# A change to a kernel

A Trainium2 kernel in raw Bass. Each change is traced through the code before it is run; then its result is given, and at the end why.

## The inputs

From the reference program:

~~~python
D_MODEL = 1024
BATCH = 1
SEQ = 1024
DEPTH = 1
N_META = 16
DN_HEAD_DIM = 128
DN_HEADS = D_MODEL // DN_HEAD_DIM
DN_KEY_DIM = DN_HEADS * DN_HEAD_DIM
DN_VAL_DIM = DN_HEADS * DN_HEAD_DIM
QKV_DIM = 2 * DN_KEY_DIM + DN_VAL_DIM
DN_CONV = 4
CHUNK = 64
LEAD_PAD = (-N_META) % CHUNK
POOL_GROUPS = 4
POOL_WINDOWS = (2, 4, 8, 16)
POOL_GROUP_DIM = D_MODEL // 8
POOL_WIDTH = POOL_GROUPS * POOL_GROUP_DIM
POOL_OUT_GROUP = D_MODEL // POOL_GROUPS
N_BRANCHES = 2
SPLIT_SIZES = (QKV_DIM, DN_VAL_DIM, DN_HEADS, DN_HEADS, POOL_WIDTH, N_BRANCHES * D_MODEL)
IN_DIM = QKV_DIM + DN_VAL_DIM + 2 * DN_HEADS + POOL_WIDTH + N_BRANCHES * D_MODEL
D_FF = 256 * ((8 * D_MODEL // 3 + 255) // 256)
FFN_CONV = 3
NORM_EPS = 1e-6
kernel_name = 'hybrid_gdn_pool_meta_block'
_drawn_inputs = setup_inputs
def setup_inputs(seed: int = 0) -> dict:
    key = jax.random.key(seed)
    ks = jax.random.split(key, 16)
    f32 = jnp.float32
    def normal(k, shape, scale):
        return jax.random.normal(k, shape, f32) * scale
    x = normal(ks[0], (BATCH, SEQ, D_MODEL), 1.0)
    meta_tokens = normal(ks[1], (N_META, D_MODEL), 1.0)
    norm_mix = 1.0 + normal(ks[2], (DEPTH, D_MODEL), 0.02)
    w_in = normal(ks[3], (DEPTH, D_MODEL, IN_DIM), D_MODEL ** -0.5)
    conv_qkv = normal(ks[4], (DEPTH, DN_CONV, QKV_DIM), DN_CONV ** -0.5)
    a_log = jnp.log(jax.random.uniform(ks[5], (DEPTH, DN_HEADS), f32, 1.0, 16.0))
    dt = jnp.exp(jax.random.uniform(ks[6], (DEPTH, DN_HEADS), f32, math.log(1e-3), math.log(1e-1)))
    dt_bias = dt + jnp.log(-jnp.expm1(-dt))
    head_norm = 1.0 + normal(ks[7], (DEPTH, DN_HEAD_DIM), 0.02)
    w_pool = normal(ks[8], (DEPTH, POOL_GROUPS, POOL_GROUP_DIM, POOL_OUT_GROUP), POOL_GROUP_DIM ** -0.5)
    pool_scale = 1.0 + normal(ks[9], (DEPTH, D_MODEL), 0.02)
    w_out = normal(ks[10], (DEPTH, D_MODEL, D_MODEL), D_MODEL ** -0.5)
    norm_ffn = 1.0 + normal(ks[11], (DEPTH, D_MODEL), 0.02)
    w_up = normal(ks[12], (DEPTH, D_MODEL, 2 * D_FF), D_MODEL ** -0.5)
    conv_ffn = normal(ks[13], (DEPTH, FFN_CONV, 2 * D_FF), FFN_CONV ** -0.5)
    w_down = normal(ks[14], (DEPTH, D_FF, D_MODEL), D_FF ** -0.5)
    norm_final = 1.0 + normal(ks[15], (D_MODEL,), 0.02)
    return {'x': x, 'meta_tokens': meta_tokens, 'norm_mix': norm_mix, 'w_in': w_in,
            'conv_qkv': conv_qkv, 'a_log': a_log, 'dt_bias': dt_bias, 'head_norm': head_norm,
            'w_pool': w_pool, 'pool_scale': pool_scale, 'w_out': w_out, 'norm_ffn': norm_ffn,
            'w_up': w_up, 'conv_ffn': conv_ffn, 'w_down': w_down, 'norm_final': norm_final}
def setup_inputs(seed=0):
    import zlib
    import numpy as np
    out = dict(_drawn_inputs(seed))
    spreads = {}
    factors = {'norm_mix': 3.842,
     'head_norm': 27.535,
     'pool_scale': 22.164,
     'norm_ffn': 15.14,
     'norm_final': 8.173}
    for name, (base, spread) in spreads.items():
        noise = np.random.default_rng([zlib.crc32(name.encode()), seed]).standard_normal(out[name].shape)
        drawn = base * np.exp(spread * noise) if base else spread * noise
        out[name] = __import__('jax').numpy.asarray(drawn.astype(out[name].dtype))
    for name, factor in factors.items():
        out[name] = (out[name] * factor).astype(out[name].dtype)
    return out
~~~

## The kernel

This version passes the check below. Parts that the changes do not touch are left out, as marked.

~~~python
from contextlib import ExitStack
import numpy as np
import concourse.bass as bass
from concourse import mybir
F32 = mybir.dt.float32
F32R = mybir.dt.float32r
ACT = mybir.ActivationFunctionType
ALU = mybir.AluOpType
AX_X = mybir.AxisListType.X
P = 128
D = 1024
SEQ = 1024
META = 16
KT = D // P
T = META + SEQ
HEADS = 8
CH = 128
# ... lines 18 to 20 left out
HALO = 2
# ... lines 22 to 54 left out
SLOTS = 3
# ... lines 56 to 77 left out
STEPS = ["P1", "TKN", "V", "TKB", "GROW", "KK", "TQ", "TKG", "O", "SU", "QK", "TQD", "OT"]
DOUBLING = []
# ... lines 80 to 82 left out
LAST_Y = DOUBLING[-1]
TOP_X = DOUBLING[-2]
HALF = CH // 2
SQ = CH // 4
assert LEVELS == [SQ // 2, SQ, HALF] and SQ == 32
PREP_STEPS = [s for s in STEPS if s not in REC and s not in DOUBLING]
FORM = {"TKN": ("kn", 0), "TKB": ("kb", 1), "TQ": ("qn", 0), "TKG": ("kg", 1), "TQD": ("qd", 0)}
PIECES = [(0, 3), (3, 6), (6, 8)]
FEATURE_HALVES = slice(0, KT // 2), slice(KT // 2, KT)
FILLS = {"P1": 2, "TKN": 0, "V": 1, "TKB": 0, "GROW": 1, "KK": 2, "TQ": 2, "TKG": 2, "O": 2, "SU": 2, "QK": 1,
         "TQD": 2, "OT": 3, "X0": 1, "Y0": 2, "X1": 1, "Y1": 1, "X2": 1, "Y2": 1}
assert sum(FILLS.values()) == 9 * len(PIECES) and FILLS["P1"] < len(PIECES)
FIRST_PLAN = ["TKN", ("pool", 0), "TKB", ("pool", 1), "GROW", ("pool", 2), ("pool", 3), "KK", ("pool", 4), "TQ",
# ... lines 96 to 114 left out
def pieces_after(name):
    first = sum(FILLS[s] for s in STEPS[:STEPS.index(name)])
    return range(first, first + FILLS[name])
def units_after(name):
    return [p // len(PIECES) for p in pieces_after(name) if p % len(PIECES) == len(PIECES) - 1]
def hybrid_block(nc, x, meta_tokens, norm_mix, w_in, conv_qkv, a_log, dt_bias, head_norm, w_pool,
                 pool_scale, w_out, norm_ffn, w_up, conv_ffn, w_down, norm_final, consts, out):
    with ExitStack() as ctx:
        def sem(name):
            return ctx.enter_context(nc.semaphore(name))
# ... lines 125 to 127 left out
        def at(name, shape, dt, offset=None):
# ... lines 129 to 174 left out
        names = ["knt", "qnt", "kbt", "nmx", "ex", "at_m"]
        live = ["qdt", "kgt", "kd", "vb", "qkm", "rr", "vv", "st", "ots"]
        (tk, form, knt, qnt, kbt, nmx, ex, at_m, bds, rrs, tth, blk, sol, upd, zs, gs, yl, qdt, kgt, kd, vb, qkm, rr,
         vv, st, ots) = plan(
            [("tk", [P, QKV_TILES, P], F32), ("form", [P, 2, HEADS, P], F32)]
            + [(n, [P, HEADS, P], F32) for n in names]
            + [("bds", [P, HEADS, SQ], F32), ("rrs", [P, HEADS, SQ], F32), ("tth", [HALF, HEADS, HALF], F32)]
# ... lines 182 to 186 left out
        xms = nmx[:, :, HALF:HALF + SQ]
        tts = nmx[:, :, HALF + SQ:P]
# ... lines 189 to 205 left out
        db = ctx.enter_context(nc.psum_tensor("db", [P, 4, 512], F32))
# ... lines 207 to 215 left out
        def square(p):
            return slice(SQ * p, SQ * (p + 1))
# ... lines 218 to 223 left out
        def first(n):
            return isinstance(n, int) and n == 0
        s_const = sem("s_const")
        s_zero = sem("s_zero")
# ... lines 228 to 272 left out
        s_ps = {n: sem(f"s_ps_{n}") for n in STEPS}
        s_ev = {n: sem(f"s_ev_{n}") for n in STEPS}
# ... lines 275 to 289 left out
        s_yg = sem("s_yg")
# ... lines 291 to 325 left out
        def heads(m, h):
            return m[:, h * HEADS // 2:(h + 1) * HEADS // 2, :]
        def dbank(name, h):
            return db[:, 2 * (STEPS.index(name) % 2) + h, :].rearrange("p (m c) -> p m c", m=HEADS // 2)
        def side(m):
            return slice(m % 2 * HALF, m % 2 * HALF + HALF)
        def tbank(b, n):
            return db[:, b, :].rearrange("p (k c) -> p k c", k=4)[:, :, 0:n]
        block = ctx.enter_context(nc.Block())
        @block.sync
        def _(sp):
            def load_w(n, src, i=0, per=3, wide=False):
                if n >= SLOTS:
                    sp.wait_ge(s_wlo, n - SLOTS + 1 + per * i)
                dst = w_raw[:, n % SLOTS, :]
                if not wide:
                    dst = dst.rearrange("p (k c) -> p k c", k=KT)
                sp.dma_start(dst, src).then_inc(s_w[n % SLOTS], 16)
            def cols(w, c0):
                return w[0, :, bass.ds(c0, P)].rearrange("(k p) c -> p k c", p=P)
# ... lines 346 to 377 left out
            def invert(c):
                sp.wait_ge(s_ev["KK"], 2 * c + 2)
                for p in range(P // SQ):
                    sp.dma_start(by_rows(blk_d)[square(p)], at_m[square(p), :, square(p)]).then_inc(s_bst, 16)
# ... lines 382 to 389 left out
            for j, c0 in enumerate((Z_COL, GA_COL, GB_COL)):
                load_w(W_ZG + j, cols(w_in, c0))
# ... lines 392 to 394 left out
            sp.wait_ge(s_zero, 4)
# ... lines 396 to 405 left out
            with sp.Fori(0, HEADS - 1) as i:
                for j, c0 in enumerate((Z_COL, GA_COL, GB_COL)):
                    load_w(W_ZG + 3 + j, cols(w_in, c0 + P + P * i), i)
# ... lines 409 to 417 left out
            def load_y(b, src, dst):
                o, w = OBLOCKS[b]
                sp.dma_start(dst[b % 2][:, :, :], src[:, o:o + w].rearrange("(k p) t -> p k t", p=P)
                             ).then_inc((s_ygin if dst is yg else s_yin)[b % 2], 16)
# ... lines 422 to 426 left out
            sp.wait_ge(s_ev["QK"], 2 * NCH)
            sp.wait_ge(s_ps["TQD"], 2 * NCH)
# ... lines 429 to 431 left out
            sp.wait_ge(s_ps[LAST_Y], 2 * (NCH - 1))
# ... lines 433 to 435 left out
            sp.wait_ge(s_ps["O"], 2 * NCH)
# ... lines 437 to 475 left out
        def _(pool):
            pool.memset(tiny[:, :], 0.0)
            pool.drain()
            pool.memset(eps_t, EPS).then_inc(s_zero, 1)
            pool.memset(prow[:, :, :], 0.0)
            pool.memset(ab_beta[:, :], 0.0)
            pool.memset(ab_g[:, :], 0.0).then_inc(s_zero, 1)
            pool.wait_ge(s_zero, 2)
# ... lines 484 to 486 left out
            def rows(v):
                return v.rearrange("o (i p) -> (o i) p", p=P)
            cf = conv_ffn.rearrange("o j (i p) -> (o j i) p", p=P)
            for dst, src in ((prow[0:R_PSC, 0, :], conv_qkv.rearrange("o j (i p) -> (o j i) p", p=P)),
                             (prow[R_PSC:R_PSC + 8, 0, :], rows(pool_scale)),
                             (prow[R_HN:R_HN + 1, 0, :], head_norm),
                             (prow[0:88, 1, :], cf[0:88, :]), (prow[0:44, 2, :], cf[88:132, :])):
                pool.dma_start(dst, src).then_inc(s_prow, 16)
            def w_low(n, i=0, per=3):
                pool.wait_ge(s_whi, n + 1 + per * i)
                pool.tensor_tensor(w_lo[:, n % SLOTS, :], w_raw[:, n % SLOTS, :],
                                   w_hi[:, n % SLOTS, :].bitcast(F32), ALU.subtract).then_inc(s_wlo, 1)
            pool.memset(xb[:, :, 0:3], 0.0)
            pool.memset(sl[:, 0:PAD], 0.0)
            pool.memset(px[:, 0:16], 0.0)
            pool.memset(pa[:, 0:16], 0.0)
            pool.memset(pb[:, 0:16], 0.0).then_inc(s_zero, 1)
            w_low(W_AB)
            w_low(W_QKV)
            w_low(W_QKV + 1)
            for j in range(2, 5):
                w_low(W_QKV + j)
            with pool.Fori(0, QKV_TILES // 3 - 1) as i:
                for j in range(5, 8):
                    w_low(W_QKV + j, i)
            for n in range(W_QKV + QKV_TILES + 2, W_ZG):
                w_low(n)
            def mask(c):
                pool.tensor_tensor(nmx[:, :, :], per_head(factor(GCUM, c)),
                                   over_heads(cst[:, C_NEG:C_NEG + P]), ALU.add).then_inc(s_nm, 1)
            def state_parts(c):
                pool.tensor_tensor(kd[:, :, :], tk[:, HEADS:2 * HEADS, :], per_head(factor(FKD, c)),
                                   ALU.mult).then_inc(s_kd, 1)
                pool.tensor_tensor(vb[:, :, :], tk[:, 2 * HEADS:, :], per_head(factor(FV, c)),
                                   ALU.mult).then_inc(s_vb, 1)
            def substitute(c):
                n = BLKS * HEADS
                low = blk[0:n, :].rearrange("p (r c) -> p r c", c=SUB)
                inv = sol[0:n, :].rearrange("p (r c) -> p r c", c=SUB)
                pool.memset(sol[0:n, :], 0.0)
                pool.drain()
                pool.memset(sol[0:n, ::SUB + 1], 1.0)
                pool.drain()
                pool.wait_ge(s_blk, 32 * c + 32)
                for j in range(SUB - 1):
                    rest = SUB - 1 - j
                    out = upd[0:n, 0:rest * (j + 1)].rearrange("p (r c) -> p r c", c=j + 1)
                    pool.tensor_tensor(out, low[:, j, j + 1:].unsqueeze(2).broadcast_to([n, rest, j + 1]),
                                       inv[:, j, 0:j + 1].unsqueeze(1).broadcast_to([n, rest, j + 1]), ALU.mult)
                    pool.drain()
                    t = pool.tensor_tensor(inv[:, j + 1:, 0:j + 1], inv[:, j + 1:, 0:j + 1], out, ALU.subtract)
                    if j < SUB - 2:
                        pool.drain()
                t.then_inc(s_sol, 1)
            pool.wait_ge(s_plo, 4)
            mask(0)
            pool.memset(tth[:, :, :], 0.0)
            pool.memset(bds[:, :, :], 0.0).then_inc(s_zero, 1)
            w_low(W_ZG)
            w_low(W_ZG + 1)
            substitute(0)
            w_low(W_ZG + 2)
            pool.wait_ge(s_gfree, U_ZG)
            pool.wait_ge(s_yb[0], 16 * 4)
# ... lines 551 to 556 stand in the diff
                pool.memset(heads(st, h), 0.0).then_inc(s_ev["SU"], 1)
            with pool.Fori(0, HEADS) as i:
                pool.wait_ge(s_ev[LAST_Y], 2 * i + 2)
                mask(i + 1)
                substitute(i + 1)
                pool.wait_ge(s_ps["SU"], 2 * i + 2)
                pool.wait_ge(s_ps["OT"], 2 * i + 2)
                pool.wait_ge(s_tk, 16 * i + 32)
                state_parts(i + 1)
                for j in range(3):
                    w_low(W_ZG + 3 + j, i)
            for n in range(3, KT):
                w_low(W_OUT + n)
            for j in range(4):
                w_low(W_UP0 + j)
            with pool.Fori(0, FFN_ITERS - 1) as i:
                for j in range(6):
                    w_low(W_FFN + j, i, 6)
            w_low(W_LAST)
            w_low(W_LAST + 1)
        @block.tensor
        def _(pe):
            def w_ready(n, i=0, per=3):
                pe.wait_ge(s_wlo, n + 1 + per * i)
            def unit(n, bank, o, w, k0=0, k1=KT):
                for k in range(k0, k1):
                    w1, w2 = (v[:, n % SLOTS, k * P:(k + 1) * P] for v in (w_hi, w_lo))
                    u1, u2 = (v[:, k, o:o + w] for v in (u_hi, u_lo))
                    for m, (wt, u) in enumerate(((w1, u1), (w1, u2), (w2, u1))):
                        mm = pe.matmul(gb[:, bank, 0:w], wt, u, start=(k == 0 and m == 0),
                                       stop=(k == KT - 1 and m == 2))
                return mm
            def turn_tokens(j):
                pe.wait_ge(s_xs, j + 1)
                n = META if j == 0 else P
                for h in range(2):
                    if j >= 2:
                        pe.wait_ge(s_u, 2 * (j - 2) + h + 1)
                    for k in range(4 * h, 4 * h + 4):
                        t = pe.transpose(db[:, 2 * (j % 2) + h, k % 4 * P:k % 4 * P + n],
                                         xs[0:n, j % 2, k * P:(k + 1) * P], cst[0:n, C_ID:C_ID + n])
                    t.then_inc(s_nt, 1)
            pe.wait_ge(s_const, 16)
            for j in range(FIRST_TOKENS[0] + 1):
                turn_tokens(j)
            later = list(range(FIRST_TOKENS[0] + 1, KT + 1))
            for b, (o, w) in enumerate(BLOCKS):
                for n in range(3):
                    q = 3 * b + n
                    w_ready(W_AB + n)
                    if q >= 3:
                        pe.wait_ge(s_gfree, q - 2)
                    for hf in range(2):
                        if later:
                            turn_tokens(later.pop(0))
# ... lines 612 to 626 left out
            def turn(n, first=False):
                pe.wait_ge(s_sl, n + 1)
                if not first:
                    pe.wait_ge(s_tm, n)
                for r, (c0, c1) in enumerate(((0, 4), (4, 8), (8, NCH))):
                    for c in range(c0, c1):
                        t = pe.transpose(db[:, r, (c - c0) * P:(c - c0 + 1) * P], sl[:, c * P:(c + 1) * P], ident)
# ... lines 634 to 638 left out
            with pe.Fori(0, QKV_TILES // 3 - 1) as i:
                for j in range(3, 6):
                    project(W_QKV + j, U_QKV + 3 * j, i)
                    turn(3 * i + j - 1)
            for g in range(4):
                project(W_POOL + g, U_POOL + 3 * g)
                if g == 0:
                    turn(QKV_TILES - 1)
                    pe.wait_ge(s_const, 32)
                    pe.wait_ge(s_ab, 1)
                    pe.wait_ge(s_prm, 3)
                    for c in range(NCH):
                        for m, src in enumerate((ab_beta, ab_g)):
                            t = pe.transpose(mb[:, (m * NCH + c) * 16:(m * NCH + c + 1) * 16],
                                             src[:, c * P:(c + 1) * P], cst[0:16, C_ID:C_ID + 16])
                    t.then_inc(s_abT, 1)
                elif g == 1:
                    pe.wait_ge(s_gtok, 1)
                    pe.matmul(mb[:, 288:288 + NCH * HEADS], cst[:, C_CUM:C_CUM + P], gtok[:, :], start=True, stop=True)
                    pe.matmul(mb[:, 360:360 + NCH * HEADS], cst[:, C_CUM + P - 1:C_CUM + P].broadcast_to([P, P]),
                              gtok[:, :], start=True, stop=True).then_inc(s_gcum, 1)
            def project_pool(q):
                g, j = GROUPS[q // 2], q
                w_ready(W_WPOOL)
                pe.wait_ge(s_plo, q // 2 + 1)
                ws = slice(g * 2 * P + (j % 2) * P, g * 2 * P + (j % 2 + 1) * P)
                w1, w2 = (v[:, W_WPOOL % SLOTS, ws] for v in (w_hi, w_lo))
                for b, (o, w) in enumerate(OBLOCKS):
                    pe.wait_ge(s_gfree, U_WPOOL - 3 + 3 * j + b + 1)
                    u1, u2 = (v[:, g, OFF + o:OFF + o + w] for v in (p_hi, p_lo))
                    for m, (wt, u) in enumerate(((w1, u1), (w1, u2), (w2, u1))):
                        mm = pe.matmul(gb[:, b, 0:w], wt, u, start=(m == 0), stop=(m == 2))
                    mm.then_inc(s_g, 1)
            def settled():
                pe.wait_ge(s_const, 32)
            def step(name, c, freed):
                bank = 2 * (STEPS.index(name) % 2)
                def each(inputs, op, tiles=False):
                    for h in range(2):
                        if tiles:
                            settled()
                        if freed:
                            pe.wait_ge(s_ev[freed[0]], freed[1] + h + 1)
                        for s, v in inputs:
                            pe.wait_ge(s, v + h + 1)
                        for m in range(4):
                            t = op(db[:, bank + h, m * P:(m + 1) * P], 4 * h + m)
                        t.then_inc(s_ps[name], 1)
                def squares(inputs, op):
                    for h in range(2):
                        settled()
                        if freed:
                            pe.wait_ge(s_ev[freed[0]], freed[1] + h + 1)
                        for s, v in inputs:
                            pe.wait_ge(s, v + h + 1)
# ... lines 694 to 699 stand in the diff
                    return lambda o, m: pe.matmul(o, a[:, m, :], b[:, m, :], start=True, stop=True)
                done = {n: (s_ev[n], 2 * (c - 1) if n in DOUBLING and n != LAST_Y else 2 * c) for n in STEPS}
                if name in FORM:
                    f, n = FORM[name]
                    pe.wait_ge(s_form[f], c + 1)
                    each([], turned(form[:, n]))
                elif name == "GROW":
# ... lines 707 to 715 stand in the diff
                    def lower(o, m):
                        for p in range(P // SQ):
                            t = pe.matmul(o[square(p), :], at_m[square(p), m, square(p)], bds[square(p), m, :],
                                          start=True, stop=True)
                        return t
                    squares([done["KK"]], lower)
                elif name == "Y0":
                    def upper(o, m):
                        for p in range(P // SQ):
                            t = pe.matmul(o[square(p), :], xms[square(p), m, :], rrs[square(p), m, :],
                                          start=True, stop=True)
                        return t
                    squares([done["X0"]], upper)
                elif name == "X1":
                    settled()
                    pe.wait_ge(s_tt, c)
                    def left_squares(o, m):
                        for p in (0, 2):
                            t = pe.matmul(o[square(p + 1), :], at_m[square(p), m, square(p + 1)], tts[square(p), m, :],
                                          start=True, stop=True)
                        return t
                    squares([], left_squares)
                elif name == "Y1":
                    def right_squares(o, m):
                        for p in (0, 2):
                            pe.matmul(o[square(p), :], xms[square(p + 1), m, :], rrs[square(p + 1), m, :],
                                      start=True, stop=True)
                        return pe.matmul(o[square(1), :], rrs[square(1), m, :], xms[square(1), m, :],
                                         start=True, stop=True)
                    squares([done["X1"], done["Y0"]], right_squares)
                elif name == TOP_X:
                    settled()
                    pe.wait_ge(s_rd, c + 1)
                    each([done["Y1"]], lambda o, m: pe.matmul(
                        o[side(m), 0:HALF], at_m[0:HALF, m, HALF:], tth[:, m, :], start=True, stop=True), True)
                elif name == LAST_Y:
                    each([done[TOP_X]], lambda o, m: pe.matmul(
                        o[side(m), 0:HALF], nmx[HALF:, m, 0:HALF], rr[HALF:, m, HALF:], start=True, stop=True), True)
                elif name == "P1":
                    pe.wait_ge(s_ev["SU"], 2 * c + 2)
                    each([done["TKG"]], product(kgt, st))
                elif name == "V":
                    pe.wait_ge(s_rd, c + 1)
                    each([done["P1"], done[LAST_Y]], product(rr, orx))
                elif name == "O":
                    def both(o, m):
                        pe.matmul(o, qdt[:, m, :], st[:, m, :], start=True, stop=False)
                        return pe.matmul(o, qkm[:, m, :], vv[:, m, :], start=False, stop=True)
                    each([done["V"], done["QK"], done["TQD"]], both)
                elif name == "SU":
                    pe.wait_ge(s_kd, c + 1)
                    each([done["V"]], product(kd, vv))
                elif name == "OT":
                    pe.wait_ge(s_on, c + 1)
                    each([], turned(orx))
# ... lines 771 to 779 left out
            pe.wait_ge(s_ev["QK"], 2)
            pe.wait_ge(s_ev["TQD"], 2)
# ... lines 782 to 795 left out
            with pe.Fori(0, HEADS) as i:
                for k, name in enumerate(STEPS):
                    held = same_banks(name, STEPS[:k])
                    c = i if name in REC else i + 1
                    if not held:
                        freed = (LAST_Y, 2 * i)
                    elif held[-1] in REC:
                        freed = (held[-1], 2 * i + 2 if held[-1] == "SU" else 2 * i)
                    else:
                        freed = (held[-1], 2 * i if held[-1] in DOUBLING else 2 * i + 2)
                    step(name, c, freed)
# ... lines 807 to 810 left out
            def back(j):
                n, c0 = (HALO, 0) if j == 0 else (P, HALO + (j - 1) * P)
                for h in range(2):
                    if j >= 1:
                        pe.wait_ge(s_h2, 2 * (j - 1) + h + 1)
                    for k in range(4):
                        t = pe.transpose(db[0:n, h, k * P:(k + 1) * P], ht[:, 4 * h + k, c0:c0 + n], ident)
                    t.then_inc(s_h2T, 1)
            def forth(j):
                n = HALO if j == 0 else P
                pe.wait_ge(s_hx, j + 1)
                for h in range(2):
                    if j >= 1:
                        pe.wait_ge(s_u2, 2 * (j - 1) + h + 1)
                    for k in range(4 * h, 4 * h + 4):
                        t = pe.transpose(db[:, 2 + h, k % 4 * P:k % 4 * P + n], hx[0:n, j % 2, k * P:(k + 1) * P],
# ... lines 827 to 829 left out
            for kind, *tile in OUT_PLAN:
# ... lines 831 to 849 left out
                elif kind == "back":
                    if tile[0] == 0:
                        pe.wait_ge(s_ev["OT"], 2 * NCH)
                        pe.wait_ge(s_ev["O"], 2 * NCH)
# ... lines 854 to 862 left out
            def down_part(n, u, q):
# ... lines 864 to 866 left out
                for m, (a, wt) in enumerate(((a1, w1), (a1, w2), (a2, w1))):
                    mm = pe.matmul(db[:, u % 4, :], a, wt, start=(q == 0 and m == 0), stop=(q == 1 and m == 2))
# ... lines 869 to 898 left out
        def _(act):
# ... lines 900 to 902 left out
            def root(j, n, src, junk, done):
                act.activation(junk, src, ACT.Square, accum_out=nss[0:n, j:j + 1])
                act.drain()
                act.activation(nss[0:n, j:j + 1], nss[0:n, j:j + 1], ACT.Sqrt, bias=eps_t[0:n, :],
                               scale=1.0 / D).then_inc(done, 1)
# ... lines 908 to 923 left out
            act.wait_ge(s_zero, 1)
            act.activation(tiny[:, 56:57], eps_t, ACT.Sqrt)
            norm_root(0)
            for j in range(KT + 1):
                if j < KT:
                    norm_root(j + 1)
                n, c0 = (META, 0) if j == 0 else (P, META + (j - 1) * P)
                for h in range(2):
                    act.wait_ge(s_nt, 2 * j + h + 1)
                    act.activation(u_hi[:, 4 * h:4 * h + 4, c0:c0 + n], tbank(2 * (j % 2) + h, n),
# ... lines 934 to 936 left out
                elif j == 6:
                    act.wait_ge(s_hd, 32)
                    act.wait_ge(s_zero, 3)
# ... lines 940 to 963 left out
            def silu(n):
                act.wait_ge(s_conv, n + 1)
                if not first(n):
                    act.wait_ge(s_tmps, 3 * n)
                act.activation(sl[:, PAD:], cacc[:, :], ACT.Silu).then_inc(s_sl, 1)
            def by_tokens(n, squared):
                if not first(n):
                    act.wait_ge(s_spill, 16 * n)
                if squared and not first(n):
                    act.wait_ge(s_ssq, n)
                for r, (c0, c1) in enumerate(((0, 4), (4, 8), (8, NCH))):
                    act.wait_ge(s_tmps, 3 * n + r + 1)
                    if squared:
                        q = act.activation(sq[:, c0:c1, :].rearrange("p c d -> p (c d)"), db[:, r, 0:(c1 - c0) * P],
                                           ACT.Square)
                    t = act.activation(tm[:, c0:c1, :].rearrange("p c d -> p (c d)"), db[:, r, 0:(c1 - c0) * P],
# ... lines 980 to 1055 left out
            def copy_halves(name, dst, c):
                for h in range(2):
                    act.wait_ge(s_ps[name], 2 * c + h + 1)
                    act.activation(heads(dst, h), dbank(name, h), ACT.Copy).then_inc(s_ev[name], 1)
            def act_step(name, c):
                if name == "TQ":
                    copy_halves(name, qnt, c)
                elif name == "TKN":
                    copy_halves(name, knt, c)
# ... lines 1065 to 1068 left out
                elif name == "GROW":
                    for h in range(2):
                        act.wait_ge(s_ev[name], 2 * c + h + 1)
                        act.activation(heads(ex, h), heads(ex, h), ACT.Exp).then_inc(s_dec, 1)
                elif name == "Y0":
                    act.wait_ge(s_ps["V"], 2 * c)
# ... lines 1075 to 1082 left out
                elif name == "O":
                    for h in range(2):
                        act.wait_ge(s_ps[name], 2 * c + h + 1)
                        act.activation(heads(ots, h), dbank(name, h), ACT.Square).then_inc(s_osq, 1)
                        act.activation(heads(orx, h), dbank(name, h), ACT.Copy).then_inc(s_ev[name], 1)
# ... lines 1088 to 1090 left out
                elif name == "OT":
                    copy_halves(name, ots, c)
                    act.wait_ge(s_ev[name], 2 * c + 2)
# ... lines 1094 to 1129 left out
            def y_high(b):
                o, w = OBLOCKS[b]
                for hf in range(2):
                    ks = slice(4 * hf, 4 * hf + 4)
                    act.wait_ge(s_y1, 2 * b + hf + 1)
                    act.activation(u_hi[:, ks, o:o + w], yo[b % 2][:, ks, :], ACT.Copy).then_inc(s_yhi, 1)
            def high2(j):
                n, c0 = (HALO, 0) if j == 0 else (P, HALO + (j - 1) * P)
                for h in range(2):
                    act.wait_ge(s_hnt, 2 * j + h + 1)
                    act.activation(u_hi[:, 4 * h:4 * h + 4, c0:c0 + n], tbank(2 + h, n), ACT.Copy).then_inc(s_u2hi, 1)
# ... lines 1141 to 1168 left out
            def take(j, before, i=0):
                dst = xg if j % 2 == 0 else xv
                for b, (o, w) in enumerate(OBLOCKS):
                    act.wait_ge(s_g, before + b + 1 + 12 * i)
                    act.activation(dst[:, o:o + w], gb[:, b, 0:w], ACT.Copy).then_inc(s_gfree, 1)
            def gate(p):
                act.wait_ge(s_cg, p + 1)
                if not first(p):
# ... lines 1177 to 1217 left out
            for hf in range(2):
                cols = slice(hf * SEQ // 2, (hf + 1) * SEQ // 2)
# ... lines 1220 to 1225 left out
        def _(dve):
            def drain():
                dve.drain()
            def scale(j):
# ... lines 1230 to 1233 left out
                dve.scalar_tensor_tensor(xs[0:n, j % 2, :], xt[0:n, j % 3, :], nss[0:n, j:j + 1], gmix[0:n, :],
                                         ALU.mult, ALU.mult).then_inc(s_xs, 1)
            dve.wait_ge(s_gmix, 32)
            scale(0)
            for j in range(KT + 1):
                if j < KT:
                    scale(j + 1)
                n, c0 = (META, 0) if j == 0 else (P, META + (j - 1) * P)
                for h in range(2):
                    dve.wait_ge(s_uhi, 2 * j + h + 1)
                    dst = slice(4 * h, 4 * h + 4), slice(c0, c0 + n)
                    dve.tensor_tensor(u_lo[:, dst[0], dst[1]], tbank(2 * (j % 2) + h, n),
                                      u_hi[:, dst[0], dst[1]].bitcast(F32), ALU.subtract).then_inc(s_u, 1)
            dve.wait_ge(s_prm, 3)
            taps = 4
            def conv(n, slot, taken=None):
                dve.wait_ge(s_gfree, U_QKV + 3 * n + 3 if taken is None else taken)
                if not first(n):
# ... lines 1252 to 1254 left out
                dve.tensor_scalar(cacc[:, :], xb[:, slot, 3:3 + T], tap(taps - 1), None, ALU.mult)
                for j in range(taps - 2, -1, -1):
                    drain()
                    t = dve.scalar_tensor_tensor(cacc[:, :], xb[:, slot, j:j + T], tap(j), cacc[:, :],
                                                 ALU.mult, ALU.add)
# ... lines 1260 to 1264 left out
            dve.wait_ge(s_zero, 3)
# ... lines 1266 to 1278 left out
            dve.tensor_scalar(ab_g[:, PAD:], ab_g[:, PAD:], hdp[:, 2:3], -1.0, ALU.mult, ALU.mult).then_inc(s_ab, 1)
# ... lines 1280 to 1286 left out
                dve.wait_ge(s_gcum, 1)
                dve.tensor_copy(gflat(GCUM), mb[:, 288:288 + NCH * HEADS])
                drain()
                dve.tensor_tensor(gtmp[:, 0, :], mb[:, 360:360 + NCH * HEADS], gflat(GCUM), ALU.subtract).then_inc(s_gsb, 1)
            def factors():
                dve.wait_ge(s_exp, 1)
                dve.reciprocal(ssq[:, 0:2 * HEADS, :], ssq[:, 0:2 * HEADS, :])
                drain()
                rq = ssq[:, 0:HEADS, :].rearrange("p h c -> p c h")
                rk = ssq[:, HEADS:2 * HEADS, :].rearrange("p h c -> p c h")
                eg = gtmp[:, 1, :].rearrange("p (c h) -> p c h", h=HEADS)
                el = gtmp[:, 2, :].rearrange("p (c h) -> p c h", h=HEADS)
                dve.tensor_scalar(fac[:, FQ], rq, float(P) ** -0.5, None, ALU.mult)
                dve.tensor_copy(fac[:, FK], rk)
                dve.tensor_tensor(fac[:, FKD], rk, el, ALU.mult)
                dve.tensor_tensor(fac[:, FKB], rk, fac[:, FV], ALU.mult)
                drain()
                dve.tensor_tensor(fac[:, FQD], fac[:, FQ], eg, ALU.mult)
                dve.tensor_tensor(fac[:, FKG], fac[:, FKB], eg, ALU.mult).then_inc(s_fac, 1)
                drain()
            def scaled(f, n, src, kind, c):
                dve.tensor_tensor(form[:, n], tk[:, src * HEADS:(src + 1) * HEADS, :], per_head(factor(kind, c)),
                                  ALU.mult).then_inc(s_form[f], 1)
            def forms_first(c):
                dve.tensor_copy(gcur, factor(GCUM, c)).then_inc(s_gcp, 1)
                dve.wait_ge(s_tk, 16 * c + 16)
                scaled("kn", 0, 1, FK, c)
                scaled("kb", 1, 1, FKB, c)
            for q, g in enumerate(GROUPS):
                if q:
                    dve.wait_ge(s_phi, q)
                dve.wait_ge(s_gfree, U_POOL + 3 * q + 3)
                src = px
                for k in range(g + 1):
                    dst = (pa, pb)[k % 2]
                    dve.tensor_tensor(dst[:, 16:], src[:, 16:], src[:, 16 - 2 ** k:16 + T - 2 ** k], ALU.add)
                    drain()
                    src = dst
                dst = pool_out(g)
                dve.tensor_scalar(dst[:, 16:], src[:, 16:], 1.0 / WINDOWS[g], None, ALU.mult)
                drain()
                dve.tensor_tensor(dst[:, 16:32], dst[:, 16:32], cst[:, C_INV + 16 * g:C_INV + 16 * g + 16], ALU.mult)
                drain()
                dve.tensor_tensor(dst[:, 16:], dst[:, 16:], px[:, 16:], ALU.subtract).then_inc(s_pw, 1)
                dve.wait_ge(s_phi, q + 1)
                dve.tensor_tensor(p_lo[:, g, :], dst[:, 16:], p_hi[:, g, :].bitcast(F32),
                                  ALU.subtract).then_inc(s_plo, 1)
                drain()
                if q == 0:
                    cumulate()
                elif q == 1:
                    factors()
                elif q == 2:
                    forms_first(0)
            def halves(name, turns, op, out_sem):
# ... lines 1342 to 1347 stand in the diff
                if name == "TKN":
                    dve.wait_ge(s_ps[name], 2 * c + 2)
                elif name == "TKB":
                    halves(name, c, lambda h: dve.tensor_copy(heads(kbt, h), dbank(name, h)), s_ev[name])
                elif name == "GROW":
                    dve.wait_ge(s_nm, c + 1)
                    halves(name, c, lambda h: dve.tensor_tensor(heads(ex, h), dbank(name, h), heads(nmx, h),
                                                                ALU.subtract), s_ev[name])
                elif name == "KK":
# ... lines 1357 to 1371 stand in the diff
                    dve.transpose(rrs[:, :, :], bds[:, :, :]).then_inc(s_rr, 1)
                elif name == "X0":
                    dve.wait_ge(s_ps[name], 2 * c)
                    dve.tensor_tensor(xms, dsquares(name), cst[:, C_LV:C_LV + SQ].unsqueeze(1).broadcast_to(
                        [P, HEADS, SQ]), ALU.mult).then_inc(s_ev[name], 2)
                elif name == "Y0":
                    dve.wait_ge(s_ps[name], 2 * c)
                    dve.tensor_tensor(rrs[:, :, :], rrs[:, :, :], dsquares(name), ALU.subtract).then_inc(s_ev[name], 2)
                    drain()
                    dve.transpose(tts, rrs[:, :, :]).then_inc(s_tt, 1)
                elif name == "X1":
                    dve.wait_ge(s_ps[name], 2 * c)
                    for p in (1, 3):
                        t = dve.tensor_copy(xms[square(p), :, :], dsquares(name)[square(p), :, :])
                    t.then_inc(s_ev[name], 2)
                elif name == "Y1":
                    dve.wait_ge(s_rd, c + 1)
                    dve.wait_ge(s_ps[name], 2 * c)
                    dve.tensor_scalar(tth[square(1), :, square(0)], dsquares(name)[square(1), :, :], -1.0, None, ALU.mult)
                    for p in (0, 2):
                        t = dve.tensor_scalar(rr[square(p), :, square(p + 1)], dsquares(name)[square(p), :, :], -1.0, None,
                                              ALU.mult)
                    t.then_inc(s_ev[name], 2)
                elif name == TOP_X:
                    for h in range(2):
                        dve.wait_ge(s_ps[name], 2 * (c - 1) + h + 1)
                        for m in range(2):
                            t = dve.tensor_copy(heads(nmx, h)[HALF:, m::2, 0:HALF],
                                                dbank(name, h)[side(m), m::2, 0:HALF])
                        t.then_inc(s_ev[name], 1)
                elif name == LAST_Y:
                    for h in range(2):
                        dve.wait_ge(s_ps[name], 2 * (c - 1) + h + 1)
                        for m in range(2):
                            t = dve.tensor_scalar(heads(rr, h)[0:HALF, m::2, HALF:],
                                                  dbank(name, h)[side(m), m::2, 0:HALF], -1.0, None, ALU.mult)
                        t.then_inc(s_ev[name], 1)
                elif name == "P1":
                    dve.wait_ge(s_vb, c + 1)
                    halves(name, c, lambda h: dve.tensor_tensor(heads(orx, h), heads(vb, h), dbank(name, h),
                                                                ALU.subtract), s_ev[name])
                elif name == "O":
                    dve.wait_ge(s_ps[name], 2 * c + 2)
                    dve.tensor_tensor(st[:, :, :], st[:, :, :], per_head(factor(EGT, c)), ALU.mult)
                    dve.wait_ge(s_osq, 2 * c + 2)
                    dve.tensor_reduce(oss, ots[:, :, :], AX_X, ALU.add).then_inc(s_oss, 1)
                elif name == "SU":
                    drain()
                    halves(name, c, lambda h: dve.tensor_tensor(heads(st, h), heads(st, h), dbank(name, h),
                                                                ALU.add), s_ev[name])
                elif name == "TQD":
                    output_scale(c - 1)
            def output_scale(c):
                dve.wait_ge(s_ort, c + 1)
                dve.reciprocal(orr, orr)
                drain()
                dve.wait_ge(s_ev["O"], 2 * c + 2)
                dve.tensor_tensor(orx[:, :, :], orx[:, :, :], per_head(orr), ALU.mult).then_inc(s_on, 1)
# ... lines 1430 to 1433 left out
            dve.wait_ge(s_zero, 5)
            for p in range(P // SQ):
                t = dve.transpose(rr[square(p), :, square(p)], bds[square(p), :, :])
            t.then_inc(s_ev[LAST_Y], 2)
            dve.drain().then_inc(s_rd, 1)
            def gated(u, i):
                t, b = divmod(u, 3)
                o, w = OBLOCKS[b]
                if t == 0:
                    dve.wait_ge(s_zsig, 3 * i + b + 1)
                    dve.scalar_tensor_tensor(zs[:, o:o + w], zs[:, o:o + w], gain(R_HN, 1), gb[:, b, 0:w],
                                             ALU.mult, ALU.mult).then_inc(s_zfree, 1)
                elif u == 5:
                    dve.wait_ge(s_gfree, U_ZG + 6 * i + 3)
                    dve.tensor_tensor(zs[:, :], zs[:, :], gs[:, :], ALU.mult).then_inc(s_zg, 1)
                elif u == 8:
                    dve.wait_ge(s_gfree, U_ZG + 6 * i + 6)
                    dve.wait_ge(s_yl, 16 * i + 16)
                    dve.tensor_tensor(gs[:, :], gs[:, :], yl[:, :], ALU.mult).then_inc(s_gg, 1)
            dve.wait_ge(s_ev["SU"], 2)
# ... lines 1454 to 1460 left out
            def y_product(b):
                s = b % 2
                dve.wait_ge(s_yin[s], 32 * (b // 2 + 1))
                for ks in FEATURE_HALVES:
                    dve.tensor_tensor(yo[s][:, ks, :], yo[s][:, ks, :], yz[s][:, ks, :], ALU.mult)
# ... lines 1466 to 1485 left out
            def residual(j):
                n = HALO if j == 0 else P
                for h in range(2):
                    dst = h2m[:, h * 512:(h + 1) * 512] if j == 0 else h2[:, j - 1, h * 512:(h + 1) * 512]
                    dve.wait_ge(s_h2x[j // 3], 32 if j < 3 else 16)
                    dve.wait_ge(s_h2T, 2 * j + h + 1)
                    dve.tensor_tensor(dst, dst, db[0:n, h, :], ALU.add).then_inc(s_h2, 1)
            def scale2(j):
# ... lines 1494 to 1497 left out
                dve.scalar_tensor_tensor(hx[0:n, j % 2, :], h2m[:, :] if j == 0 else h2[:, j - 1, :], nss[0:n, j:j + 1],
                                         gffn[0:n, :], ALU.mult, ALU.mult).then_inc(s_hx, 1)
            dve.wait_ge(s_gffn, 16)
            def low2(j):
                n, c0 = (HALO, 0) if j == 0 else (P, HALO + (j - 1) * P)
                for h in range(2):
                    dve.wait_ge(s_u2hi, 2 * j + h + 1)
                    dst = slice(4 * h, 4 * h + 4), slice(c0, c0 + n)
                    dve.tensor_tensor(u_lo[:, dst[0], dst[1]], tbank(2 + h, n),
                                      u_hi[:, dst[0], dst[1]].bitcast(F32), ALU.subtract).then_inc(s_u2, 1)
# ... lines 1508 to 1515 left out
            def conv3(dst, src, f, done, c0=0, c1=SEQ):
                def tap(j):
                    return prm[:, bass.ds(R_CF + j * 2 * FT + f, 1)]
                dve.tensor_scalar(dst[:, c0:c1], src[:, c0 + 2:c1 + 2], tap(2), None, ALU.mult)
                drain()
                dve.scalar_tensor_tensor(dst[:, c0:c1], src[:, c0 + 1:c1 + 1], tap(1), dst[:, c0:c1], ALU.mult, ALU.add)
                drain()
                dve.scalar_tensor_tensor(dst[:, c0:c1], src[:, c0:c1], tap(0), dst[:, c0:c1], ALU.mult,
                                         ALU.add).then_inc(done, 1)
            def conv3_between(dst, src, f, done, i):
                def tap(j):
                    return prm[:, bass.ds(R_CF + j * 2 * FT + f, 1)]
                dve.tensor_scalar(dst[:, :], src[:, 2:SEQ + 2], tap(2), None, ALU.mult)
                add_down(i, 0, 1)
                drain()
                dve.scalar_tensor_tensor(dst[:, :], src[:, 1:SEQ + 1], tap(1), dst[:, :], ALU.mult, ALU.add)
                add_down(i, 1, 2)
                drain()
                dve.scalar_tensor_tensor(dst[:, :], src[:, 0:SEQ], tap(0), dst[:, :], ALU.mult,
                                         ALU.add).then_inc(done, 1)
                add_down(i, 2, 3)
            def hidden(p, taken, more=3, downs=None):
                dve.wait_ge(s_gfree, taken)
                if not first(p):
# ... lines 1540 to 1548 left out
                dve.tensor_tensor(cv[:, :], cv[:, :], sg[:, :], ALU.mult).then_inc(s_act, 1)
# ... lines 1550 to 1552 left out
            def add_down(i, u0, u1):
                for u in range(u0, u1):
                    t, half = divmod(u, 2)
                    dve.wait_ge(s_dn, 16 * i + u + 1)
                    dst = h2[:, t, half * 512:(half + 1) * 512]
                    dve.tensor_tensor(dst, dst, db[:, u % 4, :], ALU.add).then_inc(s_dnfree, 1)
# ... lines 1559 to 1569 left out
            for hf in range(2):
                c0, c1 = hf * SEQ // 2, (hf + 1) * SEQ // 2
                dve.wait_ge(s_gfree, U_FFN - 1 + hf + 12 * (FFN_ITERS - 1))
                conv3(cv, xv, 2 * FT - 1, s_cv, c0, c1)
                drain()
                dve.wait_ge(s_sg, FT)
                dve.tensor_tensor(cv[:, c0:c1], cv[:, c0:c1], sg[:, c0:c1], ALU.mult).then_inc(s_act, 1)
            for hf in range(2):
                c0, c1 = hf * SEQ // 2, (hf + 1) * SEQ // 2
                dve.wait_ge(s_ahi, FT + hf)
                dve.tensor_tensor(a_lo[:, 1, c0:c1], cv[:, c0:c1], a_hi[:, 1, c0:c1].bitcast(F32),
                                  ALU.subtract).then_inc(s_alo, 1)
            def final(t):
# ... lines 1583 to 1587 left out
                dve.scalar_tensor_tensor(fino[:, t % OUT_SLOTS, :], h2[:, t, :], nss[:, t:t + 1], fing[:, :],
                                         ALU.mult, ALU.mult).then_inc(s_fin, 1)
# ... lines 1590 to 1595 left out
def kernel(**inputs):
# ... lines 1597 to 1601 left out
    arrays = {f"in_{n}": np.ascontiguousarray(inputs[n]) for n in names}
# ... lines 1603 to 1609 left out
~~~

## The check

Each version is built for the chip and then run in the instruction-level simulator with its race detector on. The run must end, and the outputs must be finite and agree with the reference within bounds. A version can fail by a data race, a semaphore race, a deadlock, NaN or inf, wrong values, a read of memory that it has not written, or a refusal by the build. The simulator fills memory that was never written with NaN and refuses most reads of bytes that still belong to an earlier tile. The race detector takes semaphore waits and drains, with what follows from them, as order. Queue order serves between TensorE's matmuls and transposes, except in the row-tile case below; on another engine it does not order a compute instruction's write after an earlier compute instruction's read, whatever the distance. It also counts as data races, when nothing orders them, two engines on one PSUM bank and 32-partition quadrant, reads included; two matmuls from different row tiles of one tiling mode into one bank and quadrant; and two Pool instructions in which different Q7 cores both read or both write the same 16 partitions, the cores being counted from each operand's start partition. A wait on an engine's compute instruction covers its earlier compute instructions. Most reads of SBUF or PSUM bytes last written under another tensor's name are refused, padding included.

## Change 1, to the kernel above

~~~diff
--- before.py
+++ after.py
@@ -551,6 +551,7 @@
             pool.wait_ge(s_yb[1], 16 * 4)
             pool.memset(rr[:, :, :], 0.0).then_inc(s_zero, 1)
             pool.memset(gs[:, 0:1], 0.0).then_inc(s_yg, 16)
+            pool.memset(qkm[HALF:, :, 0:HALF], 0.0).then_inc(s_zero, 1)
             pool.wait_ge(s_tk, 16)
             state_parts(0)
             for h in range(2):
@@ -694,6 +695,19 @@
                         for m in range(4 * h, 4 * h + 4):
                             t = op(db[:, bank, m * SQ:(m + 1) * SQ], m)
                         t.then_inc(s_ps[name], 1)
+                def pairs(inputs, a, b):
+                    for h in range(2):
+                        if freed:
+                            pe.wait_ge(s_ev[freed[0]], freed[1] + h + 1)
+                        for s, v in inputs:
+                            pe.wait_ge(s, v + h + 1)
+                        for m in range(4 * h, 4 * h + 4, 2):
+                            for c0 in (0, HALF):
+                                for e in range(2):
+                                    o = db[:, bank + h, (m + e) % 4 * P:((m + e) % 4 + 1) * P]
+                                    t = pe.matmul(o[side(e) if c0 == 0 else side(1 - e), c0:],
+                                                  a[:, m + e, c0:c0 + HALF], b[:, m + e, c0:], start=True, stop=True)
+                        t.then_inc(s_ps[name], 1)
                 def turned(src):
                     return lambda o, m: pe.transpose(o, src[:, m, :], ident)
                 def product(a, b):
@@ -707,9 +721,9 @@
                     pe.wait_ge(s_gcp, c + 1)
                     each([], lambda o, m: pe.transpose(o, gcur[:, m:m + 1].broadcast_to([P, P]), ident))
                 elif name == "KK":
-                    each([done["TKN"], done["TKB"]], product(knt, kbt))
+                    pairs([done["TKN"], done["TKB"]], knt, kbt)
                 elif name == "QK":
-                    each([done["TQ"]], product(knt, qnt))
+                    pairs([done["TQ"]], knt, qnt)
                 elif name == "X0":
                     settled()
                     pe.wait_ge(s_rr, c)
@@ -1342,6 +1356,14 @@
                 for h in range(2):
                     dve.wait_ge(s_ps[name], 2 * turns + h + 1)
                     op(h).then_inc(out_sem, 1)
+            def decayed(dst, name, h):
+                d, x, o = heads(dst, h), heads(ex, h), dbank(name, h)
+                for c0 in (0, HALF):
+                    rows = slice(c0, c0 + HALF)
+                    for e in range(2):
+                        t = dve.tensor_tensor(d[rows, e::2, c0:], o[side(e) if c0 == 0 else side(1 - e), e::2, c0:],
+                                              x[rows, e::2, c0:], ALU.mult)
+                return t
             def dsquares(name):
                 return db[:, 2 * (STEPS.index(name) % 2), 0:HEADS * SQ].rearrange("p (m c) -> p m c", m=HEADS)
             def dve_step(name, c):
@@ -1357,15 +1379,16 @@
                     for h in range(2):
                         dve.wait_ge(s_dec, 2 * c + h + 1)
                         dve.wait_ge(s_ps[name], 2 * c + h + 1)
-                        dve.tensor_tensor(heads(at_m, h), dbank(name, h), heads(ex, h), ALU.mult).then_inc(s_ev[name], 1)
+                        decayed(at_m, name, h).then_inc(s_ev[name], 1)
                     scaled("qn", 0, 0, FQ, c)
                     scaled("kg", 1, 1, FKG, c)
                 elif name == "TQ":
                     dve.wait_ge(s_ps[name], 2 * c + 2)
                     scaled("qd", 0, 0, FQD, c)
                 elif name == "QK":
-                    halves(name, c, lambda h: dve.tensor_tensor(heads(qkm, h), dbank(name, h), heads(ex, h),
-                                                                ALU.mult), s_ev[name])
+                    if first(c):
+                        dve.wait_ge(s_zero, 6)
+                    halves(name, c, lambda h: decayed(qkm, name, h), s_ev[name])
                 elif name == "OT":
                     dve.wait_ge(s_bd, 16 * (c + 1) + 16)
                     dve.wait_ge(s_rd, c + 1)
~~~

### Trace

1. The diff, hunk by hunk.
- Pool: a new memset zeroes `qkm[HALF:, :, 0:HALF]` and increments `s_zero`, between the `gs` memset and `pool.wait_ge(s_tk, 16)`.
- PE: new `pairs` issues matmuls with 128-row contraction and 64 stationary columns into `db[:, bank + h]`; increments `s_ps[name]`.
- PE: KK and QK use `pairs` instead of `each(product)`; operands `knt`, `kbt`, `qnt`.
- DVE: new `decayed` issues four `tensor_tensor` per half, reading `db` and `ex`, writing part of `dst`.
- DVE: KK writes `at_m`, QK writes `qkm` through `decayed`; QK gains `wait_ge(s_zero, 6)` on the first chunk.

2. Layout of `pairs`, h=0, m=0. `side(0)` is 0:64, `side(1)` is 64:128.
- c0=0, e=0: head 0, key columns 0:64, moving columns 0:128, into partitions 0:64, bank columns 0:128.
- c0=0, e=1: head 1 into partitions 64:128, bank columns 128:256.
- c0=64, e=0: head 0, key columns 64:128, into partitions 64:128, bank columns 64:128.
- c0=64, e=1: head 1 into partitions 0:64, bank columns 192:256.
m=2 repeats this at columns 256:512; for h=1, m=4 and 6 give `(m + e) % 4` = 0..3 in bank+1. The four regions are disjoint. Each matmul has `start=True, stop=True`, so nothing accumulates. The Trainium skill, PSUM page, says the first-matmul flag clears status bits and leaves data, so earlier regions of the bank survive.

3. Do these matmuls collide on TensorE? All read 128 partitions, so they share one row tile and differ only in column tile; queue order serves among them. Against tiled steps on the same bank, `freed` is still waited per half, as in `each`, and that wait follows a read of the earlier matmuls' results. For the other bank pair no bank is shared. The increment sits on the last matmul `t`, one per half, so `s_ps` counts stay 2c+1 and 2c+2.

4. Does `decayed` read what was written? c0=0, e=0: `o[0:64, 0::2, 0:]` to rows 0:64 of even heads. c0=0, e=1: `o[64:128, 1::2, 0:]` to rows 0:64 of odd heads. c0=64, e=0: `o[64:128, 0::2, 64:]` to rows 64:128. c0=64, e=1: `o[0:64, 1::2, 64:]` to rows 64:128. All four match step 2, and `x[rows, ...]` carries the same rows as `d`. The unwritten PSUM parts (even heads 64:128 × 0:64, odd heads 0:64 × 0:64) are not read. Only one input is in PSUM and only one in SBUF, so neither the one-PSUM-input rule nor the equal-start rule for two SBUF inputs is broken. Starts are 0 or 64, and a shift between PSUM source and SBUF output is a dim-0 choice per operand.

5. Who reads `at_m[HALF:, :, 0:HALF]`, now never written? `invert` reads `at_m[square(p), :, square(p)]`: p=2 is 64:96 × 64:96, p=3 is 96:128 × 96:128. X0 reads the same diagonals. X1 reads p=0 (0:32 × 32:64) and p=2 (64:96 × 96:128). TOP_X reads `at_m[0:HALF, m, HALF:]`. All lie in the written rows 0:64 × 0:128 or 64:128 × 64:128, so the printed readers are covered.

6. `qkm` is read whole by O: `pe.matmul(o, qkm[:, m, :], vv[:, m, :], ...)`. The lower-left block has key index above query index, where the causal decay `ex` gave zero before. The memset supplies that zero once, and `decayed` never touches the block. Order: memset, `s_zero`, DVE wait, `s_ev["QK"]`, PE `done["QK"]`. The chain holds if 6 belongs to this memset.

7. Counting `s_zero` on Pool: `eps_t` 1, `ab_g` 2, `pb` 3, `bds` 4, `rr` 5, new `qkm` 6. This fits the passing waits: DVE waits 5 before writing `rr`, SP waits 4.

8. Can `wait_ge(s_zero, 5)` be met by different increments? Increment 5 (`rr`) and increment 6 (`qkm`) come from one engine, two instructions apart, with no wait or drain between them. Increments 1 and 2 are likewise unseparated under `act.wait_ge(s_zero, 1)`. What closes the point is the check's own rule that a wait on an engine's compute instruction covers its earlier compute instructions, so the increments on one engine's compute instructions are counted in sequence. Value 5 names the `rr` memset.

9. Can the new wait hang? DVE's first QK needs `s_zero` 6, which Pool reaches only after `substitute(0)`, `w_low(W_ZG + 2)`, `pool.wait_ge(s_gfree, U_ZG)` and both `s_yb` waits at 64. If any of these needed `s_ev["QK"]` of chunk 0, a cycle would form. The printed DVE order helps only partly: `dve.wait_ge(s_zero, 5)` comes after lines 1430–1433, and lines 1454–1460 follow `dve.wait_ge(s_ev["SU"], 2)`. PE waits `s_ev["QK"], 2` at about line 780, before its loop. The place of QK in `FIRST_PLAN` is left out. `qkm` is in `live`, beside `rr`, `st`, `kd`, `vb`, whose first writes Pool holds behind the `s_yb` waits, so the old write of `qkm` plausibly also came after that point. No printed line closes a cycle.

10. Storage under the name. The memset follows the same `s_gfree` and `s_yb` waits that precede the first writes of `rr`, `gs`, `kd`, `vb` and `st`. The allocation plan is left out. Reads of `qkm` all follow writes under that name: the memset for one block, `decayed` for the rest.

11. Pool neighbours of the new memset. Its operand starts at partition 64, so counting from the start partition, cores 0..3 write partitions 64:128: core 0 writes 64:80, core 3 writes 112:128. The two instructions before it, `pool.memset(rr[:, :, :], 0.0)` and `pool.memset(gs[:, 0:1], 0.0)`, start at partition 0, so partitions 64:80 are written by core 4 and 112:128 by core 7. Different cores therefore write the same 16 partitions. No drain or wait stands between `rr`, `gs` and `qkm`. The Trainium skill, GPSIMD Engine Reference, says consecutive Pool instructions are no barrier between the Q7 cores.

12. Is it closed afterwards or by the bytes? The check's rule speaks of the same 16 partitions and includes both-read pairs, so it does not ask for the same bytes. After the memset comes `pool.wait_ge(s_tk, 16)`, a wait on a DMA semaphore that does not follow the memset, then `state_parts(0)` writing `kd` and `vb` on all 128 partitions from partition 0: the same mismatch again. Every printed Pool compute instruction of the passing kernel starts at partition 0 (`tth[:, :, :]`, `sol[0:n, :]`), so this memset is the first with a shifted core count. The pair is unordered on every schedule.

13. Weighing. The matmul layout, the PSUM reads, `at_m` coverage and the semaphore counts close. The hang of step 9 is only possible and rests on omitted lines. The core mismatch of steps 11 and 12 follows from printed lines, with the doubt that the detector may require overlapping bytes, in which case the version passes. The forecast is a data race on Pool at the `qkm` memset against its neighbours.

Verdict before the run: it fails with a data race (chance of passing: 40 in 100).

### Result

The version failed with a data race.

~~~text
RaceCondition: Serialization hazard (Pool instruction with Q7 core 4 writing SBUF partitions 64-79 then Pool instruction with Q7 core 0 writing SBUF partitions 64-79): the earlier instruction is Pool instruction #92 and engine Pool is only synchronized with Pool instructions through #88 when the current instruction issues; two Q7 cores both reading, or both writing, the same 16 SBUF partitions at the same time can corrupt data and hang the Pool engine (seen on trn2 hardware). Make the Pool engine wait for the earlier instruction's completion before it issues the current one.
Earlier instruction:
I-594 :  PL Memset out=[dt.float32@gs_94_set:[[1026, 128], [1, 1]]] mode=Const constant=0  update:S[s_yg]+=16
Current instruction:
I-595 :  PL Memset out=[dt.float32@qkm_100_set+65536:[[1024, 64], [128, 8], [1, 64]]] mode=Const constant=0  update:S[s_zero]++1
~~~

## Trying a fix

Step 11 found this fault: instruction #92 is the `gs` memset with core 4 on partitions 64-79, and the current one is the `qkm` memset with core 0. The zeroing must leave Pool's shifted cores; DVE already owns the first `qkm` write, so it belongs there.

~~~diff
--- before.py
+++ after.py
@@ -552,5 +552,4 @@
             pool.memset(rr[:, :, :], 0.0).then_inc(s_zero, 1)
             pool.memset(gs[:, 0:1], 0.0).then_inc(s_yg, 16)
-            pool.memset(qkm[HALF:, :, 0:HALF], 0.0).then_inc(s_zero, 1)
             pool.wait_ge(s_tk, 16)
             state_parts(0)
@@ -1388,5 +1387,6 @@
                 elif name == "QK":
                     if first(c):
-                        dve.wait_ge(s_zero, 6)
+                        dve.wait_ge(s_ps[name], 2)
+                        dve.memset(qkm[HALF:, :, 0:HALF], 0.0)
                     halves(name, c, lambda h: decayed(qkm, name, h), s_ev[name])
                 elif name == "OT":
~~~

Pool returns to its passing order, and `s_zero` ends at 5 again. DVE zeroes the block after both QK halves, where the passing kernel already wrote `qkm`; the later `s_ev["QK"]` increments cover the memset for O. Its bytes are disjoint from those of `decayed`. The wait needs only increments that `halves` already awaited. The remaining risk is a fault in the paired matmuls or the split reads that the Pool message hid. Chance of passing: 84 in 100.

The patched version passed the check.

The pass confirms the cure: Pool compute no longer touches `qkm`, so the mismatch with `state_parts(0)` goes too. The halved matmuls and split reads stay and gave right values. That the zeroing "must" leave Pool's shifted cores is too strict: the message asks only that Pool wait for the earlier instruction's completion, and the check counts a drain as order. "Where the passing kernel already wrote `qkm`" is loose: it wrote the first half after `s_ps` 1, not 2. On chunk 0 DVE now reads that half only after the second half's matmuls.

## Why change 1 failed

The deciding rule is the check's own: two Pool instructions in which different Q7 cores both read or, as here, both write the same 16 partitions race unless ordered, the cores being counted from each operand's start partition. Shared partitions suffice; shared bytes are not needed. Before the change the `rr` and `gs` memsets stood undrained too, protected because both start at partition 0. The message reports the hazard on trn2 hardware; nothing here was run on a chip.

The trace in hindsight. Step 11 decided it, and step 12 rightly asked for shared partitions instead of shared bytes; the message settles the doubt of step 13 that way. The second mismatch of step 12 was not reached, and the patched version lacks it.

The pass bears out the layout and coverage of steps 2, 4 and 5. The need for zeros in step 6 follows from the printed code of O, which reads `qkm` whole; no run without the zeros tested it. The pass says nothing about increments 5 and 6 in step 8 or about step 9, because the patched version has neither the sixth `s_zero` increment nor the wait for it. For step 8, an uncounted increment is safe if it is ordered after the counted ones. Step 9 rested on left-out lines and on a guess ("plausibly"), and step 10 on the left-out allocation plan. The patch avoids both questions by zeroing on DVE, behind QK's own semaphore.

To carry over. When a Pool compute instruction is added whose operand starts at a partition other than its neighbours' start, work out which core reads or writes each 16 partitions in it and in the Pool instructions before and after it. Check that a drain or completion wait separates any pair in which different cores both read or both write the same 16, even across different tensors.
